# A change to a kernel

A Trainium2 kernel in raw Bass. Each change is traced through the code before it is run; then its result is given, and at the end why.

## The inputs

From the reference program:

~~~python
D_MODEL = 1024
BATCH = 1
SEQ = 256
DEPTH = 1
ATT_HEADS = 8
HEAD_DIM = 64
ATT_WIDTH = ATT_HEADS * HEAD_DIM
CONV_GROUPS = 8
CONV_WIDTH = D_MODEL - ATT_WIDTH
CONV_K = 3
FFN_CONV_K = 3
D_FF = 2816
Q_BLOCK = 128
RMS_EPS = 1e-6
IN_COLS = 3 * ATT_WIDTH + 3 * CONV_WIDTH + 2 * D_MODEL
IN_SPLITS = (ATT_WIDTH, 2 * ATT_WIDTH, 3 * ATT_WIDTH,
             3 * ATT_WIDTH + CONV_WIDTH, 3 * ATT_WIDTH + 2 * CONV_WIDTH,
             3 * ATT_WIDTH + 3 * CONV_WIDTH, 3 * ATT_WIDTH + 3 * CONV_WIDTH + D_MODEL)
GDN_HEADS = 8
GDN_DK = 128
GDN_DV = 128
GDN_CONV = 4
GDN_CHUNK = 64
FOX_HEADS = 8
FOX_DH = 128
FOX_BLOCK = 128
D_FF_2 = 4 * D_MODEL
EPS = 1e-6
GDN_QK_W = GDN_HEADS * GDN_DK
GDN_V_W = GDN_HEADS * GDN_DV
FOX_W = FOX_HEADS * FOX_DH
IN_SPLITS_2 = (GDN_QK_W, GDN_QK_W, GDN_V_W, GDN_V_W, GDN_HEADS, GDN_HEADS,
             FOX_W, FOX_W, FOX_W, FOX_HEADS, D_MODEL, D_MODEL)
N_IN = sum(IN_SPLITS_2)
_drawn_inputs = setup_inputs
def setup_inputs(seed=0):
    out = dict(first_inputs(seed))
    for name, value in second_inputs(seed + 1).items():
        if name != "x":
            out[name + "_2"] = value
    return out
def setup_inputs(seed=0):
    import zlib
    import numpy as np
    out = dict(_drawn_inputs(seed))
    spreads = {}
    factors = {'norm_mix_g_2': 7.848,
     'gdn_norm_g_2': 8.0,
     'fox_q_norm_g_2': 21.394,
     'fox_k_norm_g_2': 8.0,
     'norm_mlp_g_2': 16.811}
    for name, (base, spread) in spreads.items():
        noise = np.random.default_rng([zlib.crc32(name.encode()), seed]).standard_normal(out[name].shape)
        drawn = base * np.exp(spread * noise) if base else spread * noise
        out[name] = __import__('jax').numpy.asarray(drawn.astype(out[name].dtype))
    for name, factor in factors.items():
        out[name] = (out[name] * factor).astype(out[name].dtype)
    return out
~~~

## The kernel

This version passes the check below. Parts that the changes do not touch are left out, as marked.

~~~python
from contextlib import ExitStack
import concourse.bass as bass
from concourse import mybir
F32 = mybir.dt.float32
F32R = mybir.dt.float32r
ALU = mybir.AluOpType
ACT = mybir.ActivationFunctionType
AX = mybir.AxisListType.X
P = 128
T = 256
D = 1024
DC = D // P
# ... lines 13 to 19 left out
NRAW = 3
# ... lines 21 to 32 left out
        self.sem, self.names = sem, names
# ... lines 34 to 38 left out
    def add(self, work):
        self.now.append(work)
# ... lines 41 to 46 left out
class Ticks:
    def __init__(self):
        self.now = 0
    def to(self, n):
        assert n >= self.now
        for _ in range(n - self.now):
            yield
        self.now = n
def squares_at(r):
    return 9 + r + max(r - 4, 0)
def head_at(h):
    return 21 + h + h // 2
BLOCKS_OUT, BLOCKS_IN, INVERT, INVERSES_OUT, INVERSES_IN, START_Y = 33, 40, 47, 55, 59, 65
# ... lines 60 to 68 stand in the diff
def two_blocks(nc, x, norm_mix_pre, w_in, conv_mix_w, w_att_branch, w_conv_branch, w_out, norm_mix_post,
               norm_ffn_pre, w_up, conv_ffn_w, w_down, norm_ffn_post, norm_mix_g_2, w_in_2, gdn_conv_w_2,
               gdn_a_log_2, gdn_dt_bias_2, gdn_norm_g_2, fox_q_norm_g_2, fox_k_norm_g_2, fox_f_bias_2,
               w_proj_gdn_2, w_proj_fox_2, w_out_2, norm_mlp_g_2, w_up_2, w_down_2, out):
    ctx = ExitStack()
    with ctx:
        base = 16640
        off = {"p": 0}
        def at(name, shape, o, dt=F32):
# ... lines 78 to 85 left out
        def sem(name):
            return ctx.enter_context(nc.semaphore(name))
        def steps(name, *names):
            return Steps(sem(name), *names)
# ... lines 90 to 98 left out
        XH = fixed("xh", [P, 8, T], F32R)
        XL = fixed("xl", [P, 8, T], F32R)
# ... lines 101 to 104 left out
        ident = fixed("ident", [P, P])
# ... lines 106 to 114 left out
        M16 = fixed("m16", [P, P])
# ... lines 116 to 118 left out
        CG = {"mix": 0, "ffn": 8, "mix2": 16, "mlp2": 24, "cmix": 32, "gn": 44, "fq": 45, "fk": 46,
# ... lines 120 to 122 left out
        def reg(name, shape, kb, dt=F32, place=0):
            return at(name, shape, R0 + kb * KB + place, dt)
# ... lines 125 to 168 left out
        sums = nc.dram_tensor("sums", [2, NH, T], F32)
# ... lines 170 to 178 left out
        Yt = reg("Yt", [P, 2, 8, P], 32)
        Tm = reg("Tm", [P, 2, 8, P], 40)
        U16 = reg("U16", [P, 16, 16], 48)
# ... lines 182 to 189 stand in the diff
        oSv = FG[:].rearrange("p a (h d) -> p a h d", h=8)
        oaH = reg("oaH", [P, 8, T], 24, F32R, place=MOVES)
        oaL = reg("oaL", [P, 8, T], 32, F32R, place=MOVES)
# ... lines 193 to 198 left out
        PS = [ctx.enter_context(nc.psum_tensor(f"ps{i}", [P, 512], F32)) for i in range(8)]
# ... lines 200 to 207 left out
        def mid(ap, n):
            return ap.unsqueeze(1).broadcast_to([ap.shape[0], n, ap.shape[1]])
        def last(ap, n):
            return ap.unsqueeze(2).broadcast_to([ap.shape[0], ap.shape[1], n])
        def e_of(r):
            hs = slice(4 * (r % 2), 4 * (r % 2) + 4)
            return E1[:, hs, :] if r >= 2 else E0[:, hs, 0:P]
        def sq_of(r):
            return Tm[:, r % 4 // 2, 4 * (r % 2):4 * (r % 2) + 4, :]
# ... lines 217 to 230 left out
        cst = steps("constants", "id0", "id", "np", "on", "tri0", "tri", "uf0", "uf", "ui0", "ui1", "ui", *(f"uv{k}" for k in range(6)),
# ... lines 232 to 270 left out
        spe = steps("small_pe", "proj", "turn", "cum", "gs")
# ... lines 272 to 294 left out
        gns = steps("gdn_squared", "s")
        gnr = steps("gdn_summed", "r")
        gnd = steps("gdn_scale", "e", "i", "D")
# ... lines 298 to 312 stand in the diff
        onA = steps("o_sq", "sq")
        onD = steps("o_dve", "red", "s2", "os", "sc")
        onP = steps("o_pow", "fa")
# ... lines 316 to 341 left out
        def unit_of(src, r0, kc, c0, mode, free=None, k0=0, first=True):
# ... lines 343 to 440 left out
        def sync(e):
            xv = x[0].rearrange("(a p) n -> p a n", p=P)
            chunks = "a (c p) -> (a c) p"
            def weights(u):
                src, s = units[u][0], u % NRAW
# ... lines 446 to 448 left out
                e.dma_start(tile_of(RAW, u), src).then_inc(raw[s], 16)
# ... lines 450 to 455 left out
            for dst, src in ((R1[8:16, :], norm_ffn_pre.rearrange(chunks, p=P)),
# ... lines 457 to 462 left out
                e.dma_start(dst, src).then_inc(ld_rows, 16)
# ... lines 464 to 487 left out
        def gpsimd(e):
# ... lines 489 to 549 left out
            def low(u):
                k, kc = halves_of(u)[1]
                H, L, R = (tile_of(t, u)[:, k:kc, :] for t in (WH, WL, RAW))
                e.wait_ge(*hi("half", 2 * u + 1))
                in_turn()
                signals(e.tensor_tensor(L, R, H.bitcast(F32), ALU.subtract), lop)
# ... lines 556 to 558 left out
            def unit(u, at=None, begins=None):
                if u + AHEAD in POOL_HALF:
                    soon.add(later(lambda: low(u + AHEAD), 4))
                for t in range(1, ticks(u) + 1):
                    if t == at:
                        begins()
                    soon.tick()
                    side.tick()
# ... lines 567 to 689 left out
        def vector(e):
            soon, side = Side(), Side()
            def low(u, h):
                k, kc = halves_of(u)[h]
                H, L, R = (tile_of(t, u)[:, k:kc, :] for t in (WH, WL, RAW))
                e.wait_ge(*hi("half", 2 * u + h))
                e.tensor_tensor(L, R, H.bitcast(F32), ALU.subtract).then_inc(lo.sem)
# ... lines 697 to 703 left out
            def unit(u, at=None, begins=None):
                if u == 0:
                    soon.add(later(lambda: (low(1, 0), low(1, 1)), 1))
                if u + AHEAD < NU:
                    soon.add(lows(u + AHEAD))
                for t in range(1, ticks(u) + 1):
                    if t == at:
                        begins()
                    soon.tick()
                    side.tick()
# ... lines 714 to 719 left out
            def copy(o, i):
                return e.tensor_copy(o, i)
# ... lines 722 to 730 left out
            def x_low(n, gcol, c):
                b = 3 + c // 2
                e.wait_ge(*xth("hi", 8 * turn_of(n) + (c | 1)))
                e.scalar_tensor_tensor(XL[:, c, :], PS[b][:, (c % 2) * 256:(c % 2 + 1) * 256], COLS[:, gcol + c:gcol + c + 1],
                                       XH[:, c, :].bitcast(F32), ALU.mult, ALU.subtract).then_inc(xtl.sem)
# ... lines 736 to 738 left out
            def post(p, u, i, a):
# ... lines 740 to 745 left out
                e.tensor_tensor(FG[:, a, sl], ps, GP[:, sl], ALU.mult).then_inc(pfg.sem)
# ... lines 747 to 750 left out
            def x2_scaled(a):
                e.wait_ge(*nrs("pow", 4 + a))
                e.wait_ge(ld_gn, 16)
                for k in (0, 512):
                    e.scalar_tensor_tensor(XS[:, a, k:k + 512], XRES[:, a, k:k + 512], rs[:, 2 + a:3 + a], GN[:, k:k + 512],
                                           ALU.mult, ALU.mult).then_inc(nsc.sem)
            def x2_low(a, h):
                e.wait_ge(*x2h("hi", 2 * a + h))
                e.tensor_tensor(x2_part(XL, a, h), x2_ps(a, h), x2_part(XH, a, h).bitcast(F32), ALU.subtract).then_inc(x2l.sem)
            def rest_of_cols():
                yield from pause(17)
                e.wait_ge(*gn("rest"))
                copy(COLS[:, 8:275], PS[7][:, 8:275]).then_inc(cols.sem)
# ... lines 764 to 799 left out
            def up_conv(v):
                i = v // 2
                ps, dst, cbase = main_ps(U_UP + v), (ya, yg)[v % 2][i % 2], (CG["cfa"], CG["cfg"])[v % 2]
                for j in range(2):
                    for d in (1, 2):
                        c = cbase + FC1 * (2 - d) + 2 * i + j
                        e.wait_ge(*(fca("y1", v) if d == 1 else fcd(f"y1{j}", v)))
                        mac(dst[:, j, d:T], ps[:, j * 256:j * 256 + T - d], COLS[:, c:c + 1], dst[:, j, d:T]).then_inc(fcd.sem)
# ... lines 808 to 817 left out
            def small():
# ... lines 819 to 821 left out
                copy(gst[:], ps[0:24, 0:256]).then_inc(sdv.sem)
                yield from pause(6)
                e.wait_ge(*spe("turn"))
                copy(gsm[:], ps[:, 256:304].rearrange("p (a n) -> p a n", a=2)).then_inc(sdv.sem)
# ... lines 826 to 829 left out
                e.tensor_tensor(G_g, gsm[:, :, 0:8], mid(hb[:, 0, :], 2), ALU.add).then_inc(sdv.sem)
                e.wait_ge(*sac("ln1"))
                e.tensor_scalar(G_G, G_g, 1.0, 0.0, ALU.mult, ALU.max).then_inc(sdv.sem)
# ... lines 833 to 835 left out
                e.tensor_scalar(hb[:, 1, :], hb[:, 1, :], -1.0, None, ALU.mult).then_inc(sdv.sem)
                e.wait_ge(*sdv("na"))
                e.tensor_tensor(G_g, G_G, mid(hb[:, 1, :], 2), ALU.mult).then_inc(sdv.sem)
                e.wait_ge(*sac("ln2"))
                e.tensor_scalar(tmp3, gsm[:, :, 8:16], -1.0, 0.0, ALU.mult, ALU.max).then_inc(sdv.sem)
                e.wait_ge(*sdv("mx2"))
                e.tensor_tensor(tmp3, tmp3, tmp2, ALU.add).then_inc(sdv.sem)
                e.tensor_tensor(gsm[:, :, 16:24], gsm[:, :, 16:24], mid(hb[:, 2, :], 2), ALU.add).then_inc(sdv.sem)
                e.wait_ge(*sac("ln3"))
                e.tensor_scalar(G_gl, gsm[:, :, 16:24], -1.0, 0.0, ALU.mult, ALU.max).then_inc(sdv.sem)
# ... lines 846 to 848 left out
                e.tensor_scalar(G_lf, G_gl, -1.0, None, ALU.mult).then_inc(sdv.sem)
                yield from pause(6)
                e.wait_ge(*spe("cum"))
                copy(CX[:, 1, :], PS[4][0:NH, 256:512]).then_inc(sdv.sem)
                e.tensor_scalar(CX[:, 0, :], PS[4][0:NH, 0:256], -1.0, None, ALU.mult).then_inc(sdv.sem)
                yield from pause(3)
                e.wait_ge(*spe("gs"))
                copy(gv_[:, 2:5].rearrange("p n a h -> p (n a h)"), PS[5][:, 0:48]).then_inc(sdv.sem)
# ... lines 857 to 869 left out
            def fox_norm(n):
# ... lines 871 to 881 left out
                e.tensor_tensor(heads4(v), heads4(v), last(root, P), ALU.mult).then_inc(fnd.sem)
# ... lines 883 to 910 left out
            def gdn_conv(v):
                ps = main_ps(U_GK + v)
                c0 = CG["gdn"] + 8 * (1, 0, 2)[v // 4] + 2 * (v % 4)
                for j in range(2):
                    for d in (1, 2, 3):
                        c = c0 + j + 24 * (3 - d)
                        dst = half_of(v // 4, slice(d, T), 2 * (v % 4) + j)
                        e.wait_ge(*(gca("y1", v) if d == 1 else gcd(f"y{d - 1}{j}", v)))
                        mac(dst, ps[:, j * 256:j * 256 + T - d], COLS[:, c:c + 1], dst).then_inc(gcd.sem)
                    yield from pause(2)
            def gdn():
# ... lines 922 to 934 left out
                e.tensor_tensor(G_D, G_D, G_beta, ALU.mult).then_inc(gnd.sem)
# ... lines 936 to 938 left out
                for h in range(NH):
                    yield from at.to(max(head_at(h) + 1, squares_at(7) + 3))
                    e.wait_ge(*gkk("p", h))
                    e.scalar_tensor_tensor(gkq[:, h], PS[3 + h % 3][:].rearrange("p (k t) -> p k t", k=2), G_D[:, 0, h:h + 1],
                                           mid(E0[:, h, :], 2), ALU.mult, ALU.mult).then_inc(gat.sem)
                    e.scalar_tensor_tensor(last1[:, h], PS[6 + h % 2][:, 0:T].rearrange("p (k t) -> p k t", k=2), G_D[:, 1, h:h + 1],
                                           mid(E1[:, h, :], 2), ALU.mult, ALU.mult).then_inc(gat.sem)
                yield from at.to(INVERT)
                e.wait_ge(blocks_in, 16)
                e.wait_ge(*b16p("i"))
                for m in range(15):
                    n, k = m + 1, 15 - m
                    t = T16[:, 0:n * k].rearrange("p (i j) -> p i j", i=n)
                    v = Y16[:, 0:n, n:16]
                    if m:
                        e.wait_ge(*b16("s", m - 1))
                    e.tensor_tensor(t, Y16[:, 0:n, m:n].broadcast_to([P, n, k]), U16[:, m:n, n:16].broadcast_to([P, n, k]), ALU.mult
                                    ).then_inc(b16.sem)
                    e.wait_ge(*b16("m", m))
# ... lines 958 to 971 stand in the diff
                yield from at.to(turn_v_at(c) + 2)
                gvs = gv[:, 4 * g:4 * g + 4, a * P:(a + 1) * P]
                e.wait_ge(*ch_pe[c]("tv"))
                e.wait_ge(*gnp("rt"))
                e.tensor_tensor(gvs, heads4(PS[3 + c][:]), last(G_rt[:, a, 4 * g:4 * g + 4], P), ALU.mult).then_inc(ch_dve[c].sem)
            def chain(c):
                a, g = c // 2, c % 2
                Y, Z = (v[:, a, 4 * g:4 * g + 4, :] for v in (Yt, Tm))
                B4 = heads4(PS[3 + c][:])
                pe, me = ch_pe[c], ch_dve[c]
                at = Ticks()
                for i in levels:
                    yield from at.to(level_at(c, i) + 3)
                    e.wait_ge(*pe(f"p{i}"))
                    e.tensor_tensor(Z, B4, mid(ML[:, i, :], 4), ALU.mult).then_inc(me.sem)
                    yield from at.to(level_at(c, i) + 6)
                    e.wait_ge(*pe(f"y{i}"))
                    e.tensor_tensor(Y, Y, B4, ALU.add).then_inc(me.sem)
            def solve(g):
                at = Ticks()
                yield from at.to(solve_at(g) + 4)
                rest = gv[:, 4 * g:4 * g + 4, P:T]
                e.wait_ge(*so_pe[g]("Z"))
                e.tensor_tensor(rest, rest, heads4(PS[5 + g][:]), ALU.subtract).then_inc(so_dve[g].sem)
                if g:
                    yield from at.to(solve_at(g) + 5)
                    side.add(o_norm(0))
                    yield from at.to(solve_at(g) + 11)
                    side.add(o_norm(1))
            def o_norm(a):
# ... lines 1002 to 1004 left out
                e.tensor_reduce(os_, Tm[:, a], AX, ALU.add).then_inc(onD.sem)
                e.tensor_scalar(s2, s2, 1e-6, 128e-6, ALU.add, ALU.mult).then_inc(onD.sem)
                e.wait_ge(*onD("s2", a))
                e.scalar_tensor_tensor(os_, os_, 1.0 / 128, s2, ALU.mult, ALU.add).then_inc(onD.sem)
                yield from pause(4)
                e.wait_ge(*onP("fa", a))
                e.tensor_tensor(oSv[:, a, :, :], oSv[:, a, :, :], last(G_fac[:, a, :], P), ALU.mult).then_inc(onD.sem)
            def o_turn():
                tmps = Tm[:, 0].rearrange("p h d -> p (h d)")
                for i in range(4):
                    tmp = tmps[:, (i % 2) * 512:(i % 2) * 512 + 512]
                    sl = slice(2 * i, 2 * i + 2)
                    e.wait_ge(*otp("t", i))
                    e.wait_ge(*gzs("g", i))
                    if i >= 2:
                        e.wait_ge(*oth("hi", i - 2))
                        e.wait_ge(*otd("lo", i - 2))
                    e.scalar_tensor_tensor(tmp, PS[3 + i][:], COLS[:, CG["gn"]:CG["gn"] + 1], flat(gz[:, sl, :]), ALU.mult,
                                           ALU.mult).then_inc(otd.sem)
                    yield from pause(2)
                    e.wait_ge(*oth("hi", i))
                    e.tensor_tensor(flat(oaL[:, sl, :]), tmp, flat(oaH[:, sl, :]).bitcast(F32), ALU.subtract).then_inc(otd.sem)
                    yield
# ... lines 1028 to 1037 left out
            copy(COLS[:, 0:8], PS[7][:, 0:8]).then_inc(cols.sem)
# ... lines 1039 to 1050 left out
            for i in range(2):
# ... lines 1052 to 1055 left out
                e.tensor_tensor(flat(pp[:]), main_ps(U_CV + 3 * i + 1), flat(ccs[:]), ALU.mult).then_inc(cvd.sem)
# ... lines 1057 to 1060 left out
                e.tensor_tensor(flat(cvy[:]), main_ps(U_CV + 3 * i + 2), flat(cvy[:]), ALU.mult).then_inc(cvd.sem)
# ... lines 1062 to 1071 left out
            for i in range(4):
# ... lines 1073 to 1079 left out
                e.tensor_tensor(flat(m[:]), main_ps(U_YA + i), flat(sga[:, sl, :]), ALU.mult).then_inc(ymd.sem)
# ... lines 1081 to 1116 left out
            low(U_FQ + 1, 0)
            x2_low(0, 0)
            x2_low(0, 1)
# ... lines 1120 to 1127 stand in the diff
            part()
            part(U_FQ + 3)
            side.add(small())
# ... lines 1131 to 1155 left out
            for i in range(4):
# ... lines 1157 to 1159 left out
                e.wait_ge(*gb("g", i))
                e.tensor_tensor(flat(mbv[:, 2 * i:2 * i + 2, :]), main_ps(U_GB + 2 * i + 1), flat(sgb[i % 2][:]), ALU.mult
                                ).then_inc(yb.sem)
# ... lines 1163 to 1169 stand in the diff
                v = sg2[:, sl, :]
                end_of(U_YG + i)
                e.wait_ge(*ga2("g", i))
                e.tensor_tensor(flat(v), main_ps(U_YG + i), flat(v), ALU.mult).then_inc(ygd.sem)
# ... lines 1174 to 1186 left out
            def last_factor(a):
                f = factor[:, a:a + 1]
                e.wait_ge(*nsq("sq", 6 + a))
                e.tensor_scalar(f, ss[:, a:a + 1], 1.0 / D, 1e-6, ALU.mult, ALU.add).then_inc(f3.sem)
# ... lines 1191 to 1193 left out
                e.tensor_tensor(f, f, rs[:, a:a + 1], ALU.mult).then_inc(f3.sem)
# ... lines 1195 to 1216 left out
        def scalar(e):
# ... lines 1218 to 1231 left out
            def unit(u, at=None, begins=None):
                if u == 0:
                    high(1, 0)
                    high(1, 1)
                if u + AHEAD < NU:
                    high(u + AHEAD, 0)
                    soon.add(second_high(u + AHEAD))
                for t in range(1, ticks(u) + 1):
                    if t == at:
                        begins()
                    soon.tick()
                    side.tick()
# ... lines 1244 to 1252 left out
            def copy(o, i, scale=1.0):
                return e.activation(o, i, ACT.Copy, scale=scale)
# ... lines 1255 to 1261 left out
            def x_high(n, gcol, g):
                e.wait_ge(*ntr("turn", 4 * turn_of(n) + g))
# ... lines 1264 to 1275 left out
            def x2_high(a, h):
                e.wait_ge(*x2t("t", 2 * a + h))
                copy(x2_part(XH, a, h), x2_ps(a, h)).then_inc(x2h.sem)
            def attention(s):
                zs, ex, _, d = (att[n][s] for n in range(4))
                z, O, o = PS[3 + 2 * s], PS[7], 64 * s
                me = att_act[s]
                for i in range(4):
                    yield
                    e.wait_ge(*att_pe[s]("z", i))
                    copy(zs[:], z[:, 0:384]).then_inc(me.sem)
                    e.wait_ge(*me("z0", i))
                    e.activation(ex[:], zs[:], ACT.Abs).then_inc(me.sem)
                    e.wait_ge(*me("ab", i))
                    e.activation(ex[:], ex[:], ACT.Exp, scale=-1.0).then_inc(me.sem)
                    e.wait_ge(*me("ex", i))
                    e.activation(ex[:], ex[:], ACT.Ln, bias=1.0).then_inc(me.sem)
                    yield from pause(14)
                    e.wait_ge(*att_pool[s]("kd", i))
                    e.activation(d[:], d[:], ACT.Exp).then_inc(me.sem)
                    yield from pause(3)
                    e.wait_ge(*att_pe[s]("o", i))
                    copy(oH[o:o + 64, i, :], O[o:o + 64, 0:256]).then_inc(me.sem)
                    yield from pause(2)
            def conv_mix_high(i):
                e.wait_ge(*cvd("cb", i))
                copy(ycH[:, 2 * i:2 * i + 2, :], cvy[:]).then_inc(cva.sem)
            def y_att_high(i):
                e.wait_ge(*ymd("s", i))
                copy(m1H[:, 2 * i:2 * i + 2, :], mt[i % 2][:]).then_inc(ymh.sem)
            def up_gelu(i):
# ... lines 1307 to 1311 left out
                copy(fH[:, 2 * i:2 * i + 2, :], ya[i % 2][:]).then_inc(fhi.sem)
            def small_weights_high():
                yield from pause(19)
                e.wait_ge(ld_gsw, 32)
                copy(gswH[:], gsw[:]).then_inc(gwh.sem)
            def small():
# ... lines 1318 to 1345 left out
                for dst, k, landed in ((GR, 1, gates_in), (CS, 0, sums_in)):
                    e.dma_start(dst[:].rearrange("p h t -> p (h t)"), sums[k].rearrange("h t -> (h t)").partition_broadcast(P)
                                ).then_inc(landed, 16)
# ... lines 1349 to 1364 left out
            def fox_norm(n):
# ... lines 1366 to 1368 left out
                dst = (fqT[:, hs, a * P:(a + 1) * P], fkT[:, hs, a, :])[k]
# ... lines 1370 to 1376 left out
                e.activation(dst, heads4(PS[6 + n % 2][:]), ACT.Identity, scale=COLS[:, CG[key]:CG[key] + 1]).then_inc(fnk.sem)
            def fox_attention(s):
# ... lines 1379 to 1381 left out
                me, dv = fox_act[s], fox_dve[s]
                yield from pause(15)
                for i in range(4):
# ... lines 1385 to 1387 left out
                    for n, (u, v) in enumerate(halves):
                        e.activation(sc[:, u:v], sc[:, u:v], ACT.Exp, bias=m0[:, n:n + 1], accum_out=l0[:, n:n + 1]
                                     ).then_inc(me.sem)
                    yield from pause(3)
                    e.wait_ge(*dv("rec", i))
                    for n, (u, v) in enumerate(halves):
                        e.activation(sc[:, u:v], sc[:, u:v], ACT.Identity, scale=l0[:, n:n + 1]).then_inc(me.sem)
                    yield from pause(9)
                    e.wait_ge(*fox_pe[s]("t", i))
                    copy(sT[s][:], S[:, 0:384]).then_inc(me.sem)
                    yield from pause(4)
                    e.wait_ge(*fox_pe[s]("o", i))
                    copy(obH[:, h, :], O[:, 0:256]).then_inc(me.sem)
# ... lines 1401 to 1408 left out
            def silu(dst, v):
                e.wait_ge(*gcd("y31", v))
                e.activation(dst, dst, ACT.Silu).then_inc(gsl.sem)
            def gdn():
                at = Ticks()
                for r in range(8):
                    yield from at.to(squares_at(r) + 1)
# ... lines 1416 to 1429 left out
                yield from at.to(BLOCKS_OUT)
                e.wait_ge(*gat("y", NH - 1))
                for a, src in enumerate((gkq[:, :, 0, 0:P], last1[:, :, 0, :])):
                    e.dma_start(blocks[8 * a:8 * a + 8, 0:P, :].rearrange("h s t -> s h t"), src).then_inc(blocks_out, 16)
                yield from at.to(BLOCKS_IN)
                e.wait_ge(blocks_out, 32)
                for s in range(2):
                    e.wait_ge(*fox_dve[s]("ol", 3))
# ... lines 1438 to 1454 stand in the diff
            def solve(g):
                hsl = slice(4 * g, 4 * g + 4)
                pe, me = so_pe[g], so_act[g]
                at = Ticks()
                for k, step in enumerate(("W0", "o0", "W1", "o1")):
                    yield from at.to(solve_at(g) + (1, 5, 7, 10)[k])
                    a = k // 2
                    e.wait_ge(*pe(step))
                    if step in ("W0", "W1"):
                        copy(gv[:, hsl, a * P:(a + 1) * P], heads4(PS[3 + 2 * a + g][:])).then_inc(me.sem)
                    else:
                        copy(oSv[:, a, hsl, :], heads4(PS[3 + g][:])).then_inc(me.sem)
                        if g:
                            side.add(o_norm(a))
            def o_norm(a):
# ... lines 1470 to 1472 left out
                e.activation(Tm[:, a], oSv[:, a, :, :], ACT.Square).then_inc(onA.sem)
            def o_turn():
                tmps = Tm[:, 0].rearrange("p h d -> p (h d)")
                for i in range(4):
                    yield from pause(2)
                    e.wait_ge(*otd("g", i))
                    copy(flat(oaH[:, 2 * i:2 * i + 2, :]), tmps[:, (i % 2) * 512:(i % 2) * 512 + 512]).then_inc(oth.sem)
                    yield
            def y_gdn_high(i):
                sl = slice(2 * i, 2 * i + 2)
                e.wait_ge(*ygd("s", i))
                copy(mH[:, sl, :], sg2[:, sl, :]).then_inc(ygh.sem)
            def gate(u, dst, done, f=ACT.Sigmoid):
                end_of(u)
                e.activation(dst, main_ps(u).rearrange("p (c t) -> p c t", c=2), f).then_inc(done.sem)
# ... lines 1488 to 1504 left out
            def keep_half(u, a, dst, kept):
                end_of(u, a)
                copy(dst, main_ps(u, a)).then_inc(kept.sem)
# ... lines 1508 to 1512 left out
            for i in range(2):
# ... lines 1514 to 1517 left out
                copy(flat(ccs[:]), main_ps(U_CV + 3 * i)).then_inc(cva.sem)
# ... lines 1519 to 1555 left out
            for v in range(FC1):
                unit(U_UP + v)
                i = v // 2
                dst, cbase = (ya, yg)[v % 2][i % 2], (CG["cfa"], CG["cfg"])[v % 2] + 2 * FC1 + 2 * i
# ... lines 1560 to 1614 left out
            for i in range(2):
                u, sl = U_FV + 2 * i + 1, slice(512 * i, 512 * i + 512)
# ... lines 1617 to 1640 left out
                gate(u, sgb[i % 2][:], gb)
                unit(u + 1)
            for i in range(4):
# ... lines 1644 to 1650 stand in the diff
                if i < 3:
                    soon.add(later(lambda i=i: y_gdn_high(i), 0))
                else:
                    y_gdn_high(i)
            def out2(i, a):
                sl = slice(512 * i, 512 * i + 512)
# ... lines 1657 to 1681 left out
        def tensor(e):
            side = Side()
            def turn(o, i):
                return e.transpose(o, i, ident[:])
            def mul(o, l, r, start=True, stop=True):
                return e.matmul(o, l, r, start=start, stop=stop, skip_group_check=True)
            def unit(u, xh, xl, x_hi=None, x_lo=None, fresh=False, by_parts=False, from_norm=False, at=None, begins=None):
                _, kc, mode, bank, k0, first, done = units[u]
# ... lines 1690 to 1736 left out
            def part(u, a, xh, xl, x_hi, x_lo, at=None, begins=None):
                _, kc, _, bank, k0, first, done = units[u]
# ... lines 1739 to 1742 left out
                for n, (q, j) in enumerate(order):
                    if first and n == 0:
                        e.wait_ge(*frees[bank + a - MAIN])
# ... lines 1746 to 1759 left out
                    if n % 3 == 2:
                        side.tick()
                        if n // 3 + 1 == at:
                            begins()
# ... lines 1764 to 1771 stand in the diff
                        warm(WARM[1])
                    for c in range(8):
                        b, j = 3 + c // 2, c % 2
                        if c in (0, 4):
                            e.wait_ge(*nsc(("lo", "up")[c // 4], 2 * n + a))
# ... lines 1777 to 1782 stand in the diff
                    k = turn(x2_ps(a, h)[:, c, :], XS[:, a, (4 * h + c) * P:(4 * h + c + 1) * P])
                k.then_inc(x2t.sem)
            def x2_hi(a, q):
# ... lines 1786 to 1788 left out
            def turns_of_out2(i, a):
                e.wait_ge(*w2s("s", 2 * i + a))
                for c in range(4 * i, 4 * i + 4):
                    k = turn(PS[3 + c // 2][:, (c % 2) * 256 + a * P:(c % 2) * 256 + (a + 1) * P], XS[:, a, c * P:(c + 1) * P])
# ... lines 1793 to 1802 left out
            def rest_of_gains():
                yield from pause(16)
                e.wait_ge(ld_rows, 16 * N_ROWS)
                e.wait_ge(*cols("g0"))
# ... lines 1807 to 1813 stand in the diff
                rows = slice(o, o + 64)
                me, ac, dv, po = att_pe[s], att_act[s], att_dve[s], att_pool[s]
                for i in range(4):
                    h = s + 2 * i
                    kk, qq = kT[rows, i, :], qT[rows, i, :]
                    e.wait_ge(*qk("qk", 2 + i // 2))
                    if i:
                        e.wait_ge(*ac("z0", i - 1))
                    e.matmul(z[:, 0:256], kk[:, 0:P], qq, start=True, stop=True)
                    e.matmul(z[:, 256:384], kk[:, P:T], qq[:, P:T], start=True, stop=True).then_inc(me.sem)
                    yield from pause(10)
                    e.wait_ge(*po("ks", i))
                    if i:
                        e.wait_ge(*dv("d", i - 1))
# ... lines 1828 to 1833 stand in the diff
                    if i:
                        e.wait_ge(*dv("ol", i - 1))
                    else:
                        e.wait_ge(*cols("rest"))
                    mul(O[rows, 0:256], vS[:, 0, h * 64:(h + 1) * 64], d[:, 0:256], True, False)
                    mul(O[rows, 128:256], vS[:, 1, h * 64:(h + 1) * 64], d[:, 256:384], False, True).then_inc(me.sem)
                    yield from pause(3)
            def small():
# ... lines 1842 to 1844 left out
                for q in range(8):
                    e.wait_ge(*x2_lo(1, q))
                    for j, (l, r) in enumerate(((gswH, XH), (gswL, XH), (gswH, XL))):
# ... lines 1848 to 1851 left out
                for a in range(2):
                    k = e.transpose(ps[:, 256 + 24 * a:280 + 24 * a], gst[:, a * P:(a + 1) * P], ident[0:24, 0:24])
# ... lines 1854 to 1856 left out
                e.wait_ge(*cst("ui"))
                mul(ps4[0:NH, 0:128], G_lf[:, 0, :], UF[:], True, True)
                mul(ps4[0:NH, 128:256], G_lf[:, 0, :], ones[:], True, False)
                mul(ps4[0:NH, 128:256], G_lf[:, 1, :], UF[:], False, True)
# ... lines 1861 to 1865 left out
                e.wait_ge(*cst("ob"))
# ... lines 1867 to 1871 left out
                mul(ps5[:, 40:48], ONE0[:], G_g[:, 1, :], False, True).then_inc(spe.sem)
# ... lines 1873 to 1882 left out
            def fox_attention(s):
                S, O, sc = PS[3 + s], PS[5 + s], sS[s]
                me, ac, dv = fox_pe[s], fox_act[s], fox_dve[s]
                yield from pause(15)
                for i in range(4):
                    h = s + 2 * i
                    e.wait_ge(*fnk("fin", 7))
                    if i:
                        e.wait_ge(*ac("sT", i - 1))
# ... lines 1892 to 1894 left out
                    mul(S[:, 128:384].rearrange("p (a d) -> p a d", a=2), fqT[:, h, 128:256], fkT[:, h]).then_inc(me.sem)
# ... lines 1896 to 1898 left out
                    e.wait_ge(*ac("n1", i))
                    for n in range(3):
                        k = turn(S[:, n * P:(n + 1) * P], sc[:, n * P:(n + 1) * P])
                    k.then_inc(me.sem)
                    yield from pause(4)
                    e.wait_ge(*ac("sT", i))
# ... lines 1905 to 1908 left out
                    mul(O[:, 128:256], fvm[:, 1, h * P:(h + 1) * P], sT[s][:, 256:384], False, True).then_inc(me.sem)
                    yield from pause(3)
            def gdn():
# ... lines 1912 to 1937 left out
                settle(5)
            def turned_v(c):
                a, g = c // 2, c % 2
                at = Ticks()
                yield from at.to(turn_v_at(c))
                e.wait_ge(*gsl("v"))
                e.wait_ge(*gat("y", NH - 1))
                for j in range(4):
                    k = turn(PS[3 + c][:, j * P:(j + 1) * P], gv[:, 4 * g + j, a * P:(a + 1) * P])
                k.then_inc(ch_pe[c].sem)
                if c == 3:
                    settle(7)
            def chain(c):
# ... lines 1951 to 1954 left out
                Y, Z = ([v[:, a, h, :] for h in hs] for v in (Yt, Tm))
                me, ac, dv = ch_pe[c], ch_act[c], ch_dve[c]
                def products(l, r):
                    for j in range(4):
                        k = e.matmul(o[j], l[j], r[j], start=True, stop=True)
# ... lines 1960 to 1979 stand in the diff
                me, ac, dv = so_pe[g], so_act[g], so_dve[g]
                at = Ticks()
                def products(b, *pairs):
                    for j, h in enumerate(hs):
                        for n, (l, r) in enumerate(pairs):
                            k = mul(PS[b][:, j * P:(j + 1) * P], l(h), r(h), n == 0, n == len(pairs) - 1)
                    k.then_inc(me.sem)
                def w(a):
                    return lambda h: gv[:, h, a * P:(a + 1) * P]
                yield from at.to(solve_at(g))
                for n in (g, g + 2):
                    e.wait_ge(*ch_dve[n]("Y2"))
                products(3 + g, (lambda h: Yt[:, 0, h, :], w(0)))
                yield from at.to(solve_at(g) + 3)
                e.wait_ge(*ac("W0"))
                products(5 + g, (lambda h: gkq[:, h, 0, P:T], w(0)))
                products(3 + g, (lambda h: gkq[:, h, 1, 0:P], w(0)))
                yield from at.to(solve_at(g) + 6)
                e.wait_ge(*dv("R1"))
                products(5 + g, (lambda h: Yt[:, 1, h, :], w(1)))
                yield from at.to(solve_at(g) + 9)
                e.wait_ge(*ac("W1"))
                products(3 + g, (lambda h: gkq[:, h, 1, P:T], w(0)), (lambda h: last1[:, h, 1, :], w(1)))
                settle(7)
            def o_turn():
                e.wait_ge(*onD("sc", 1))
                for i in range(4):
                    for j in range(2):
                        for a in range(2):
                            k = turn(PS[3 + i][:, j * 256 + a * P:j * 256 + (a + 1) * P], oSv[:, a, 2 * i + j, :])
                    k.then_inc(otp.sem)
                settle(7)
                yield
            e.wait_ge(*cst("id"))
            warm(WARM[2])
            e.wait_ge(ld_r, 16)
            e.transpose(PS[7][:, 0:8], R1[0:8, :], ident[0:8, 0:8]).then_inc(gn.sem)
# ... lines 2017 to 2048 left out
            part(U_FQ, 0, XH, XL, x2_hi, x2_lo)
            part(U_FQ + 1, 0, XH, XL, x2_hi, x2_lo)
            side.add(fox_norm(0))
            part(U_FQ + 2, 0, XH, XL, x2_hi, x2_lo, at=3, begins=lambda: x2_turn(1, 0))
            x2_turn(1, 1)
            part(U_FQ, 1, XH, XL, x2_hi, x2_lo)
            side.add(small())
            part(U_FQ + 1, 1, XH, XL, x2_hi, x2_lo)
            side.add(fox_norm(1))
            part(U_FQ + 2, 1, XH, XL, x2_hi, x2_lo)
            for n in range(2, 8, 2):
                if n > 2:
                    unit(U_FQ + n, XH, XL)
                unit(U_FQ + n + 1, XH, XL, at=5, begins=lambda n=n: side.add(fox_norm(n)))
# ... lines 2063 to 2072 left out
                    side.add(solve(g))
            for u in range(U_FV, U_GB):
                unit(u, XH, XL, at=6 if u == U_GK + 8 else None, begins=gdn_begins)
            for i in range(4):
# ... lines 2077 to 2083 stand in the diff
                unit(U_WO2 + i, mH, mL, lambda q: ygh("hi", q // 2), lambda q: ygd("lo", q // 2), fresh=i < 2)
                if i % 2:
                    side.add(out2_turned(i // 2))
            for i in range(FC2 // 2):
                unit(U_UP2 + i, XH, XL, **(x_of(3) if i == 0 else {}))
                if i == 0:
                    settle(7)
# ... lines 2091 to 2116 left out
~~~

## The check

Each version is built for the chip and then run in the instruction-level simulator with its race detector on. The run must end, and the outputs must be finite and agree with the reference within bounds. A version can fail by a data race, a semaphore race, a deadlock, NaN or inf, wrong values, a read of memory that it has not written, or a refusal by the build. The simulator fills memory that was never written with NaN and refuses most reads of bytes that still belong to an earlier tile.

## Change 1, to the kernel above

~~~diff
--- before.py
+++ after.py
@@ -60,9 +60,9 @@
 def turn_v_at(c):
     return 54 + 2 * c
 def level_at(c, i):
-    return 75 + 2 * c + 8 * i
+    return 73 + 2 * c + 8 * i
 def solve_at(g):
-    return 106 + 2 * g
+    return 104 + 2 * g
 def pause(n):
     for _ in range(n):
         yield
@@ -182,8 +182,10 @@
         Y16 = reg("Y16", [P, 16, 16], 49)
         T16 = reg("T16", [P, 64], 50)
         Yc = reg("Yc", [P, 16, 16], 51)
+        Z16 = reg("Z16", [P, 16, 16], 52)
+        Zc = reg("Zc", [P, 16, 16], 53)
         blocks = nc.dram_tensor("blocks", [16, P + 1, P], F32)
-        inverses = nc.dram_tensor("inverses", [P, 256], F32)
+        inverses = nc.dram_tensor("inverses", [2, P, 256], F32)
         gz = reg("gz", [P, 8, T], 60)
         sg2 = reg("sg2", [P, 8, T], 68)
         mbv = XS[:].rearrange("p a (c t) -> p (a c) t", t=T)
@@ -298,15 +300,16 @@
         gnp = steps("gdn_root", "rt")
         gkk = steps("gdn_products", "p")
         gat = steps("gdn_decayed", "x", "y")
-        blocks_out, blocks_in, inverses_out, inverses_in = (
-            sem(n) for n in ("blocks_out", "blocks_in", "inverses_out", "inverses_in"))
+        blocks_out, blocks_in, inverses_out, inverses_in, turned_in = (
+            sem(n) for n in ("blocks_out", "blocks_in", "inverses_out", "inverses_in", "turned_in"))
         b16p = steps("blocks_start", "z", "i")
         b16 = steps("blocks_inverse", "m", "s")
+        b16t = steps("blocks_turned", "t")
         levels = range(len(LEVELS))
-        ch_pe = [steps(f"chain_pe{i}", "tv", *(f"{k}{i}" for i in levels for k in ("t", "p", "y"))) for i in range(4)]
-        ch_act = [steps(f"chain_act{i}", *(f"T{i}" for i in levels)) for i in range(4)]
+        ch_pe = [steps(f"chain_pe{i}", "tv", *(f"{k}{i}" for i in levels for k in ("t", "p", "y") if i or k != "t")) for i in range(4)]
+        ch_act = [steps(f"chain_act{i}", *(f"T{i}" for i in levels[1:])) for i in range(4)]
         ch_dve = [steps(f"chain_dve{i}", "rv", *(f"{k}{i}" for i in levels for k in ("U", "Y"))) for i in range(4)]
-        ch_start = [steps(f"chain_start{i}", "Y") for i in range(4)]
+        ch_start = [steps(f"chain_start{i}", "Z", "Y") for i in range(4)]
         so_pe = [steps(f"solve_pe{i}", "W0", "Z", "o0", "W1", "o1") for i in range(2)]
         so_act = [steps(f"solve_act{i}", "W0", "o0", "W1", "o1") for i in range(2)]
         so_dve = [steps(f"solve_dve{i}", "R1") for i in range(2)]
@@ -958,14 +961,22 @@
                     e.tensor_tensor(v, v, t, ALU.subtract).then_inc(b16.sem)
                     if m % 2:
                         yield from at.to(INVERT + (m + 1) // 2)
-                for c in range(4):
+                e.wait_ge(*b16("s", 14))
+                copy(Z16[:], Y16[:].rearrange("p i j -> p j i")).then_inc(b16t.sem)
+                def spread(dst, src, c):
                     a, g = c // 2, c % 2
+                    e.tensor_tensor(dst[:, a, 4 * g:4 * g + 4, :].rearrange("p h (n j) -> p h n j", j=16),
+                                    src[:, 8 * a + 4 * g:8 * a + 4 * g + 4, :].unsqueeze(2).broadcast_to([P, 4, 8, 16]),
+                                    mid(M16[:], 4).rearrange("p h (n j) -> p h n j", j=16), ALU.mult).then_inc(ch_start[c].sem)
+                e.wait_ge(*cst("m2"))
+                for c in range(6):
                     yield from at.to(START_Y + c)
-                    e.wait_ge(inverses_in, 16)
-                    e.wait_ge(*cst("m2"))
-                    e.tensor_tensor(Yt[:, a, 4 * g:4 * g + 4, :].rearrange("p h (n j) -> p h n j", j=16),
-                                    Yc[:, 8 * a + 4 * g:8 * a + 4 * g + 4, :].unsqueeze(2).broadcast_to([P, 4, 8, 16]),
-                                    mid(M16[:], 4).rearrange("p h (n j) -> p h n j", j=16), ALU.mult).then_inc(ch_start[c].sem)
+                    if c < 4:
+                        e.wait_ge(turned_in, 16)
+                        spread(Tm, Zc, c)
+                    if c >= 2:
+                        e.wait_ge(inverses_in, 16)
+                        spread(Yt, Yc, c - 2)
             def turned_v(c):
                 a, g = c // 2, c % 2
                 at = Ticks()
@@ -1120,8 +1131,8 @@
             post(1, U_FQ - 1, 1, 1)
             low(U_FQ + 1, 1)
             low(U_FQ + 2, 0)
+            low(U_FQ + 2, 1)
             x2_scaled(1)
-            low(U_FQ + 2, 1)
             x2_low(1, 0)
             x2_low(1, 1)
             side.add(fox_norm(0))
@@ -1163,7 +1174,7 @@
             for i in range(4):
                 unit(U_GZ + i)
             for i in range(4):
-                unit(U_G2 + i, 5 if i == 1 else None, lambda: side.add(o_turn()))
+                unit(U_G2 + i, 3 if i == 1 else None, lambda: side.add(o_turn()))
             for i in range(4):
                 unit(U_YG + i)
                 sl = slice(2 * i, 2 * i + 2)
@@ -1438,17 +1449,19 @@
                 e.dma_start(U16[:], blocks[:].rearrange("a s t -> (a s t)").rearrange("(p x) -> p x", p=P)[:, 0:16 * P].rearrange(
                     "p (i t) -> p i t", t=P)[:, :, 0:16]).then_inc(blocks_in, 16)
                 yield from at.to(INVERSES_OUT)
-                e.wait_ge(*b16("s", 14))
-                e.dma_start(inverses[:], Y16[:].rearrange("p i j -> p (i j)")).then_inc(inverses_out, 16)
+                e.wait_ge(*b16t("t"))
+                for k, src in enumerate((Z16, Y16)):
+                    e.dma_start(inverses[k], src[:].rearrange("p i j -> p (i j)")).then_inc(inverses_out, 16)
                 yield from at.to(INVERSES_IN)
-                e.wait_ge(inverses_out, 16)
-                e.dma_start(Yc[:], inverses[:].rearrange("p x -> (p x)").rearrange("(a s j) -> s a j", s=P, j=16)
-                            ).then_inc(inverses_in, 16)
+                e.wait_ge(inverses_out, 32)
+                for k, (dst, landed) in enumerate(((Zc, turned_in), (Yc, inverses_in))):
+                    e.dma_start(dst[:], inverses[k].rearrange("p x -> (p x)").rearrange("(a s j) -> s a j", s=P, j=16)
+                                ).then_inc(landed, 16)
             def chain(c):
                 a, g = c // 2, c % 2
                 Z = Tm[:, a, 4 * g:4 * g + 4, :]
                 at = Ticks()
-                for i in levels:
+                for i in levels[1:]:
                     yield from at.to(level_at(c, i) + 1)
                     e.wait_ge(*ch_pe[c](f"t{i}"))
                     copy(Z, heads4(PS[3 + c][:])).then_inc(ch_act[c].sem)
@@ -1644,7 +1657,7 @@
                 unit(U_GZ + i)
                 gate(U_GZ + i, gz[:, 2 * i:2 * i + 2, :], gzs, ACT.Silu)
             for i in range(4):
-                unit(U_G2 + i, 5 if i == 1 else None, lambda: side.add(o_turn()))
+                unit(U_G2 + i, 3 if i == 1 else None, lambda: side.add(o_turn()))
                 gate(U_G2 + i, sg2[:, 2 * i:2 * i + 2, :], ga2)
             for i in range(4):
                 unit(U_YG + i)
@@ -1764,8 +1777,8 @@
             def warm(n):
                 for _ in range(n):
                     mul(PS[7][:, 0:P], ident[:], ident[:])
-            def settle(bank):
-                mul(PS[bank][:, 0:P], ident[0:64, :], ident[0:64, :])
+            def settle(bank, n=16, rows=slice(0, 64)):
+                mul(PS[bank][:, 512 - n:512], ident[rows, :], ident[rows, 0:n])
             def norm(n):
                 for a in range(2):
                     if a and n:
@@ -1777,6 +1790,7 @@
                         k = turn(PS[b][:, j * 256 + a * P:j * 256 + (a + 1) * P], XS[:, a, c * P:(c + 1) * P])
                         if a and j:
                             k.then_inc(ntr.sem)
+                settle(7)
             def x2_turn(a, h):
                 e.wait_ge(*nsc(("lo", "up")[h], 4 + a))
                 for c in range(4):
@@ -1807,7 +1821,7 @@
                 for src, n, c in ((R1, 47, 0), (R2, 66, 47), (R3, 66, 113), (R4, 96, 179)):
                     k = e.transpose(PS[7][:, c:c + n], src[0:n, :], ident[0:n, 0:n])
                 k.then_inc(gn.sem)
-                settle(6)
+                settle(6, P)
             def attention(s):
                 _, _, sp_, d = (att[n][s] for n in range(4))
                 z, C, O, o = PS[3 + 2 * s], PS[4 + 2 * s], PS[7], 64 * s
@@ -1828,6 +1842,8 @@
                     mul(C[:, 0:256], TRI[:], sp_[:, 0:256], True, False)
                     mul(C[:, 128:256], ones[:], sp_[:, 256:384], False, True)
                     mul(C[:, 256:384], TRI[:], sp_[:, 256:384], True, True).then_inc(me.sem)
+                    if s:
+                        settle(5, rows=rows)
                     yield from pause(7)
                     e.wait_ge(*ac("w", i))
                     e.wait_ge(*vv("v", 1))
@@ -1960,20 +1976,23 @@
                     k.then_inc(me.sem)
                 at = Ticks()
                 for i in levels:
-                    yield from at.to(level_at(c, i))
                     if i:
+                        yield from at.to(level_at(c, i))
                         e.wait_ge(*dv(f"Y{i - 1}"))
+                        for j in range(4):
+                            k = turn(o[j], Y[j])
+                        k.then_inc(me.sem)
+                    yield from at.to(level_at(c, i) + 2)
+                    if i:
+                        e.wait_ge(*ac(f"T{i}"))
                     else:
                         e.wait_ge(*dv("rv"))
-                        e.wait_ge(*ch_start[c]("Y"))
-                    for j in range(4):
-                        k = turn(o[j], Y[j])
-                    k.then_inc(me.sem)
-                    yield from at.to(level_at(c, i) + 2)
-                    e.wait_ge(*ac(f"T{i}"))
+                        e.wait_ge(*ch_start[c]("Z"))
                     products(AT, Z)
                     yield from at.to(level_at(c, i) + 5)
                     e.wait_ge(*dv(f"U{i}"))
+                    if i == 0:
+                        e.wait_ge(*ch_start[c]("Y"))
                     products(Z, Y)
             def solve(g):
                 hs = range(4 * g, 4 * g + 4)
@@ -2077,7 +2096,7 @@
                 unit(U_GB + 2 * i, XH, XL)
                 unit(U_GB + 2 * i + 1, obH, obL, lambda q: fox_act[q % 2]("oh", q // 2), lambda q: fox_dve[q % 2]("ol", q // 2))
             for u in range(U_GZ, U_YG):
-                unit(u, XH, XL, at=5 if u == U_G2 + 1 else None, begins=lambda: side.add(o_turn()))
+                unit(u, XH, XL, at=3 if u == U_G2 + 1 else None, begins=lambda: side.add(o_turn()))
             for i in range(4):
                 unit(U_YG + i, oaH, oaL, lambda q: oth("hi", q // 2), lambda q: otd("lo", q // 2))
             for i in range(4):
~~~

### Trace

1. Hunks in order.
- `level_at` and `solve_at` each drop by 2 ticks.
- `Z16`, `Zc` are added at KB 52 and 53 (1 KiB each); `inverses` becomes `[2, P, 256]`.
- Semaphores `turned_in`, `b16t` are added; `ch_pe` and `ch_act` lose `t0`/`T0`; `ch_start` gains "Z" before "Y".
- Vector `gdn` copies a transpose into `Z16`, then six trips spread `Zc` into `Tm` and `Yc` into `Yt`.
- Vector: `low(U_FQ + 2, 1)` moves above `x2_scaled(1)`.
- `o_turn` begins at tick 3, not 5 (vector, scalar, tensor).
- Scalar `gdn`: two stores and two loads; scalar `chain` starts at level 1.
- `settle` now writes columns 512-n:512 with selectable rows; it is added to `norm` (bank 7) and to attention `s = 1` (bank 5); the gains call becomes `settle(6, P)`.
- Tensor `chain` skips the level 0 turn.

2. Algebra of level 0. Before, Z was the transpose of Y, made by `turn(o[j], Y[j])` and a scalar copy. Now `copy(Z16[:], Y16[:].rearrange("p i j -> p j i"))` transposes each 16x16 block in its own partition. The flat view `(a s j)` with s=P maps partition 8a+n, row i to s=16n+i, for both halves. `spread` multiplies by `M16`, keeping the diagonal block. The transpose of a block-diagonal matrix is the block-diagonal of transposes, so Z is unchanged in value. Unused triangles of `Y16` are covered by the wait `b16p("i")` before the inversion, after "z".

3. The store and load chain. The last `b16` step is m=14, and `e.wait_ge(*b16("s", 14))` precedes the copy, which closes the same-engine read-after-write. Scalar waits `b16t("t")`; that implies `Y16` is final too. The two stores raise `inverses_out` to 32, and `e.wait_ge(inverses_out, 32)` is the sum of both full increments. The Trainium skill says two DMAs sharing a semaphore mislead at partial counts; 32 is the total, so both have landed. The loads have separate semaphores, each waited at 16. Closed.

4. `spread` trips. c=0 (tick 65): `turned_in`, Z of chain 0. c=2 (67): Z of chain 2, then `inverses_in`, Y of chain 0. c=5 (70): Y of chain 3 only. Each `ch_start[c]` receives Z first, then Y, so "Z" is 1 and "Y" is 2, matching the names. `mid(M16[:], 4)` and the shape [P,4,8,16] are the earlier ones. `cst("m2")` is waited before the first trip.

5. Is `Tm` free at tick 65? It held `sq_of(r)` squares. Scalar's writes of them belong to squares up to `squares_at(7)` = 19; the vector engine has since waited on `gkk("p", 7)`, produced at `head_at(7)` = 31. Tensor waited `gns("s", 5 + h)` before the products of heads 0 to 2, so those writes are over. The issuing lines of the sums are left out, but the tick numbers place them first. Old scalar T0 no longer writes there.

6. Chain level 0 on tensor. `ac("T0")` is gone together with its producer (`levels[1:]`), and `ch_pe` names become tv, p0, y0, t1, p1, y1, t2, p2, y2, the order emitted. `products(AT, Z)` waits `dv("rv")`, which frees bank 3+c from the turned values, and `ch_start("Z")`. Vector waits p0, overwrites Z with masked B4, and signals U0. Tensor waits U0 and "Y", then `products(Z, Y)`. Vector waits y0 and adds to Y. Level 1: `Y0` is waited before the turn; scalar waits t1 before writing Z, and t1 follows y0 on tensor, so the old Z has been read. Level 2 repeats this.

7. Ticks and deadlock. Vector: copy about 54, spreads 65 to 70, U0 of chain 0 at 76. Scalar: 55 waits on the vector's 54; the load at 59 feeds the vector's 65. Tensor: 75 needs Z from 65; the second products at 78 need Y from 67. Chain 3 level 2 starts at 73+6+16 = 95 and its Y2 issues at 101. `solve(0)` at 104 needs chains 0 and 2 (Y2 at 99); `solve(1)` at 106 needs chain 3 (101). No wait points to a later tick of a blocked engine. `o_norm(1)` starts at 117, two earlier, as does `o_turn`, so their spacing is unchanged; `o_turn` also needs `gzs`, produced in the preceding GZ units. Tensor still waits `onD("sc", 1)`. Closed.

8. `Z16` and `Zc` memory. Vector writes `Z16` after `blocks_in`; scalar issued that load after `fox_dve[s]("ol", 3)`, so the fox attention buffers are retired. Whether another live buffer occupies KB 52 to 54 lies in left-out declarations; the printed ones place `Yc` at 51 to 52 and `gz` from 60. No printed overlap.

9. `low(U_FQ + 2, 1)` earlier. It waits `hi("half", 2u+1)`. Could scalar produce that only after `x2_high(1, 0)`, which needs `x2_scaled(1)`? Tensor runs `part(U_FQ + 2, 0, ...)` before `x2_turn(1, 1)`, so that high half must already precede `x2_high(1, 1)`. Its place relative to `x2_high(1, 0)` is left out. A cycle needs that narrow placement; no printed line shows it. The increment order of `lo` is unchanged, since only `x2_scaled(1)`, on `nsc`, is crossed.

10. `settle` in attention. For s=1, z is `PS[5]`, columns 0:384, and C is `PS[6]`. The write is `PS[5][:, 496:512]`. Scalar's z copy of trip i: tensor waited `po("ks", i)`, whose input descends from the scalar chain starting at `z0` (the pool lines are left out). The next z waits `ac("z0", i - 1)`. z groups are single start matmuls, so clearing the bank's bits loses nothing. `ident[64:128]` with z's rows 64:128 is the same row tile; K matches on both operands.

11. `settle(6, P)` now writes columns 384:512, part of chunk 7 of the turned x, where it used to write chunk 6. It comes after `pause(16)` and `cols("g0")`; a unit consumes all eight x chunks, and its waits on the low parts imply both readers of chunk 7 are finished. `settle(5)` in `gdn`: bank 5 last held head 5, and the old version wrote into the same fully read bank.

12. `settle(7)` in `norm`. For n=0, bank 7 columns 0:8 hold the first gains, read by `copy(COLS[:, 0:8], PS[7][:, 0:8])`. The bytes are disjoint from 496:512. A bank conflict by the Trainium skill's PSUM page needs both at once; tensor has waited `nsc("up", 1)`, and the order of that scale against the copy lies in left-out lines. For n>0, `warm` already writes this bank earlier in the same norm. This stays a residual doubt.

13. Weighing. The rewritten inversion path closes on every wait and value. Residual doubts are the bank 7 overlap in `norm(0)`, the hidden scalar order around `U_FQ + 2`, and unseen neighbours of KB 52 to 54. The riskiest new access is the vector write of Z into `Tm` read by `products(AT, Z)`, closed by `e.wait_ge(*ch_start[c]("Z"))`. The forecast is a pass.

Verdict before the run: it passes the check (chance of passing: 80 in 100).

### Result

The version passed the check. It also gave the right result on a Trainium2 chip.

## Why change 1 passed

A near version failed with a data race:

~~~text
PsumBankConflict: PSUM bank conflict (core 0): PE WRITE(ps5) and the earlier PE WRITE(ps5) both use PSUM bank 5, partitions 0-31, and nothing orders them: the earlier instruction is PE instruction #352 and engine PE is only synchronized with PE instructions through #351. PSUM collision: two Tensor Engine matmuls from different row tiles (stationary operands at SBUF partitions 0 and 64, tiling mode 64x128) write the same PSUM bank quadrant (partitions 0-127 and 0-127) without ordering. The PE array runs different row tiles of one tiling mode concurrently; on trn2 this is NRT error 1004 (PSUM_COLLISION) at 4 or more fp32 columns per matmul and silently wrong sums at 1-2 columns.
[cut]
~~~

From that version to this one:

~~~diff
--- before.py
+++ after.py
@@ -1778,6 +1778,6 @@
                 for _ in range(n):
                     mul(PS[7][:, 0:P], ident[:], ident[:])
-            def settle(bank, n=16):
-                mul(PS[bank][:, 512 - n:512], ident[0:64, :], ident[0:64, 0:n])
+            def settle(bank, n=16, rows=slice(0, 64)):
+                mul(PS[bank][:, 512 - n:512], ident[rows, :], ident[rows, 0:n])
             def norm(n):
                 for a in range(2):
@@ -1844,5 +1844,5 @@
                     mul(C[:, 256:384], TRI[:], sp_[:, 256:384], True, True).then_inc(me.sem)
                     if s:
-                        settle(5)
+                        settle(5, rows=rows)
                     yield from pause(7)
                     e.wait_ge(*ac("w", i))
~~~

The easiest place to break is the new `settle` in attention `s = 1`. There `z` is `PS[5]`, and `kk` and `qq` start at partition 64. The added call writes `PS[5][:, 496:512]` and increments no semaphore.

The near version called `settle(5)`, whose `ident[0:64, :]` sits in row tile 0, while the `z` matmuls use row tile 64. Its message names exactly this: two PE writes of ps5, stationary operands at partitions 0 and 64, mode 64x128. The pair is likely `settle` and the next trip's `z` matmul. The message says PE is synchronized only through #351 and the earlier write is #352, which fits a matmul without an increment placed just after the `C` matmul that has one. `ac("z0", i - 1)` does not cover it.

`settle(5, rows=rows)` puts the stationary operand at partition 64 too, so both writes share one row tile. The rule is in the message and on the Trainium skill's PSUM page: different row tiles of one tiling mode may not write one bank and quadrant unordered, and distinct columns do not help. Queue order suffices within one row tile. The `start=True` clears bits only; each printed `z` group is a single matmul, so no sum is lost.

The inverse path also holds: `ch_start[c]("Z")` and `ch_start[c]("Y")` guard the two spreads.

The trace in hindsight. The forecast was right. Step 10 decided it: it placed `z` in `PS[5]` and saw that `ident[64:128]` and z's rows form "the same row tile". Step 13 then left that access out and ranked the write into `Tm` as the riskiest, which understates it. The recounted ticks, semaphore totals and banks agree with the code. Steps 5, 8, 9, 10, 11 and 12 rested partly on left-out lines: the readers of the squares, neighbours of KB 52 to 54, the scalar order near `U_FQ + 2`, the Pool lines, the readers of bank 6, and the bank 7 copy in `norm(0)`. The passing check found no fault at any of them; the one run on a chip gave the right result but does not prove that every schedule is free of races.

To carry over. When a filler matmul without an increment is added to a PSUM bank and quadrant that K=64 matmuls of the same tiling mode also write, check that its stationary operand starts in the same row tile as theirs, or that a wait or an explicit drain orders the writes; distinct columns of the bank do not make it safe.
